# A change to a kernel

A Trainium2 kernel in raw Bass. Each change is traced through the code before it is run; then its result is given, and at the end why.

## The inputs

From the reference program:

~~~python
D_MODEL = 1024
BATCH = 1
SEQ = 256
DEPTH = 2
D_FF = 2816
A_HEADS = 8
A_KV_HEADS = 2
A_HEAD_DIM = 64
WINDOW = 128
A_BLOCK = 128
B_HEADS = 4
B_KEY_DIM = 128
B_VAL_DIM = 128
B_CHUNK = 64
C_HEADS = 16
C_Q_RANK = 256
C_KV_RANK = 256
C_NOPE = 64
C_ROPE = 32
C_V = 64
C_QBLOCK = 128
ROPE_THETA = 10000.0
LN_EPS = 1e-5
RMS_EPS = 1e-6
DEEPNORM_ALPHA = (2 * DEPTH) ** 0.25
DEEPNORM_BETA = (8 * DEPTH) ** -0.25
N_EVEN = (DEPTH + 1) // 2
N_ODD = DEPTH // 2
N_SUB = 3
A_Q_W = A_HEADS * A_HEAD_DIM
A_KV_W = A_KV_HEADS * A_HEAD_DIM
B_K_W = B_HEADS * B_KEY_DIM
B_V_W = B_HEADS * B_VAL_DIM
HYB_SPLITS = (A_Q_W, A_KV_W, A_KV_W, B_K_W, B_K_W, B_K_W, B_V_W, B_V_W)
HYB_IN = sum(HYB_SPLITS)
HYB_OUT = A_Q_W + B_V_W
MLA_DOWN = C_Q_RANK + C_KV_RANK + C_ROPE
F32 = jnp.float32
kernel_name = 'hybrid_swa_hgrn2_mla_macaron_deepnorm_adaln'
_drawn_inputs = setup_inputs
def setup_inputs(seed: int = 0) -> dict:
    key = jax.random.key(seed)
    ks = jax.random.split(key, 24)
    nrm = lambda k, shape, s: jax.random.normal(k, shape, F32) * s
    d = D_MODEL
    return {
        'x': nrm(ks[0], (BATCH, SEQ, d), 1.0),
        'c': nrm(ks[1], (BATCH, d), 1.0),
        'positions': jnp.broadcast_to(jnp.arange(SEQ, dtype=jnp.int32), (BATCH, SEQ)),
        'ada_w': nrm(ks[2], (DEPTH, d, N_SUB * 3 * d), 0.1 * d ** -0.5),
        'ada_b': nrm(ks[3], (DEPTH, N_SUB * 3 * d), 0.01),
        'ln_g': 1.0 + nrm(ks[4], (DEPTH, N_SUB, d), 0.01),
        'ln_b': nrm(ks[5], (DEPTH, N_SUB, d), 0.01),
        'ffn_w_gate': nrm(ks[6], (DEPTH, 2, d, D_FF), d ** -0.5),
        'ffn_w_up': nrm(ks[7], (DEPTH, 2, d, D_FF), d ** -0.5),
        'ffn_w_down': nrm(ks[8], (DEPTH, 2, D_FF, d), DEEPNORM_BETA * D_FF ** -0.5),
        'hyb_w_in': nrm(ks[9], (N_EVEN, d, HYB_IN), d ** -0.5),
        'hyb_w_out': nrm(ks[10], (N_EVEN, HYB_OUT, d), DEEPNORM_BETA * HYB_OUT ** -0.5),
        'attn_sink': nrm(ks[11], (N_EVEN, A_HEADS), 0.5),
        'hgrn_lb_logits': nrm(ks[12], (DEPTH + 1, B_K_W), 0.1),
        'hgrn_norm_w': 1.0 + nrm(ks[13], (N_EVEN, B_HEADS, B_VAL_DIM), 0.01),
        'mla_w_down': nrm(ks[14], (N_ODD, d, MLA_DOWN), d ** -0.5),
        'mla_q_norm': 1.0 + nrm(ks[15], (N_ODD, C_Q_RANK), 0.01),
        'mla_kv_norm': 1.0 + nrm(ks[16], (N_ODD, C_KV_RANK), 0.01),
        'mla_w_uq': nrm(ks[17], (N_ODD, C_Q_RANK, C_HEADS * (C_NOPE + C_ROPE)), C_Q_RANK ** -0.5),
        'mla_w_ukv': nrm(ks[18], (N_ODD, C_KV_RANK, C_HEADS * (C_NOPE + C_V)), C_KV_RANK ** -0.5),
        'mla_w_out': nrm(ks[19], (N_ODD, C_HEADS * C_V, d), DEEPNORM_BETA * (C_HEADS * C_V) ** -0.5),
    }
def setup_inputs(seed=0):
    import zlib
    import numpy as np
    out = dict(_drawn_inputs(seed))
    spreads = {}
    factors = {'ada_b': 6.899,
     'attn_sink': 8.0,
     'hgrn_lb_logits': 8.0,
     'hgrn_norm_w': 8.0,
     'mla_q_norm': 8.0,
     'mla_kv_norm': 8.0}
    for name, (base, spread) in spreads.items():
        noise = np.random.default_rng([zlib.crc32(name.encode()), seed]).standard_normal(out[name].shape)
        drawn = base * np.exp(spread * noise) if base else spread * noise
        out[name] = jnp.asarray(drawn.astype(out[name].dtype))
    for name, factor in factors.items():
        out[name] = (out[name] * factor).astype(out[name].dtype)
    return out
~~~

## The kernel

This version passes the check below. Parts that the changes do not touch are left out, as marked.

~~~python
import math
from contextlib import ExitStack
import numpy as np
import concourse.bass as bass
from concourse import mybir
F32 = mybir.dt.float32
F32R = mybir.dt.float32r
I32 = mybir.dt.int32
ALU = mybir.AluOpType
ACT = mybir.ActivationFunctionType
AX = mybir.AxisListType
P = 128
D = 1024
SEQ = 256
DFF = 2816
KD = D // P
NT = SEQ // P
# ... lines 18 to 25 left out
RING = 6
RAW = 3
SLOT = 2048
# ... lines 29 to 31 left out
def build(nc, A, out):
# ... lines 33 to 40 left out
    with ExitStack() as ctx:
        def sb(name, shape, dt=F32):
            return ctx.enter_context(nc.sbuf_tensor(name, shape, dt))
        def sem(name):
            return ctx.enter_context(nc.semaphore(name))
        w_raw = sb("w_raw", [P, RAW, SLOT])
        w_hi = sb("w_hi", [P, RING, SLOT], F32R)
        w_lo = sb("w_lo", [P, RING, SLOT], F32R)
        x = sb("x", [P, NT, D])
        hT_hi = sb("hT_hi", [P, KD, SEQ], F32R)
        hT_lo = sb("hT_lo", [P, KD, SEQ], F32R)
        gate_row = sb("gate_row", [P, D])
        spare_row = sb("spare_row", [P, D])
        c_row = sb("c_row", [P, D])
# ... lines 55 to 73 left out
        ada_raw = [arena[:, n:n + D] for n in (0, 1024, 2048, 4096, 5120, 6144)]
# ... lines 75 to 122 left out
        m_o = sb("m_o", [P, NT, D])
# ... lines 124 to 136 left out
        gate_dram = nc.dram_tensor("gate_scratch", (6, D), F32, kind="Internal").ap()
# ... lines 138 to 141 left out
        raw_full = [sem(f"raw_full{i}") for i in range(RAW)]
        hi_ready = sem("hi_ready")
        lo_ready = [sem(f"lo_ready{i}") for i in range(RING)]
        slot_free = [sem(f"slot_free{i}") for i in range(RING)]
        ada_full = [sem(f"ada_full{i}") for i in range(ADA_RING)]
        piece_done = sem("piece_done")
        consts_in = sem("consts_in")
        cond_in = sem("cond_in")
        cond_spread = sem("cond_spread")
# ... lines 151 to 156 stand in the diff
        head_f = sem("head_f")
        head_hi = sem("head_hi")
        head_h = sem("head_h")
        head_full = [sem(f"head_full{a}") for a in range(HEAD)]
        gate_col_ready = sem("gate_col_ready")
        gate_out = sem("gate_out")
        x_in = [sem(f"x_in{t}") for t in range(NT)]
        ident_ready = sem("ident_ready")
        cond_ready = sem("cond_ready")
        first_mods = sem("first_mods")
        mods_ready = sem("mods_ready")
        gate_ready = sem("gate_ready")
        gu_done = sem("gu_done")
        silu_done = sem("silu_done")
        hid_ready = sem("hid_ready")
        hid_tr = sem("hid_tr")
# ... lines 173 to 241 left out
        STAGE_PIECES = {0: (HEAD, 64), 2: (64, 100), 3: (100, 136), 5: (136, 144)}
# ... lines 243 to 249 left out
        def pieces_done(n):
            return n - sum(a < n for a in COLUMN)
        COLUMN = (1,)
        head_raw = [arena[:, n:n + D] for n in (7168, 8192, 9216)] + [gate_row[:, :]]
        head_raw += [m_o[:, h, :] for h in range(2)] + ada_raw
        head_raw += head_raw[0:4]
# ... lines 256 to 261 stand in the diff
            if s == 0 and i < BACK:
                return (Y[0][0], Y[0][1], Y[1][0], Y[1][1], G[0], G[1])[i]
            return G[i % 2]
        def up_slot(s, c, k):
            if s == 0 and c < 3:
                return c + 3 * (k // 4)
# ... lines 268 to 280 left out
            c, t = UNITS[i]
            if i < 17:
                return [] if t else [3 * (c + 1) + 1] if i else [3, 4]
            return {17: [30, 31], 18: [32], 19: [33]}.get(i, [])
        def pieces_of(s):
            if s not in STAGE_PIECES:
# ... lines 287 to 293 stand in the diff
            else:
                counts = [0 if i in (10, 17) else 4 if i == 11 else 2 for i in range(1, 20)]
            n = {}
            for i, count in enumerate(counts):
                n[1 + i] = range(a, a + count)
                a += count
# ... lines 300 to 307 left out
        FREES = {("proj", 3): 0, ("kT", 0): 2, ("proj", 6): 4, ("proj", 8): 6, ("A", 0): 8, ("A", 2): 10, ("A", 6): 12}
        def hybrid_plan():
# ... lines 310 to 313 left out
            yield from (("A", 0), ("M", 0), ("hi", 11), ("ln", 1), ("Y", 2), ("proj", 10), ("Z", 2), ("A", 1), ("O", 0),
                        ("M", 1), ("Y", 3), ("lo", 11), ("Z", 3), ("hi", 12), ("proj", 11), ("A", 2), ("O", 1), ("M", 2),
                        ("Y", 4))
            yield from attention_step(0, 8)
            yield from (("lo", 12), ("A", 3), ("O", 2), ("M", 3), ("Z", 4), ("Y", 5), ("hi", 13), ("proj", 12))
            yield from attention_step(1, 8)
            yield from (("O", 3), ("Z", 5), ("A", 4), ("M", 4), ("Y", 6))
            yield from attention_step(2, 8)
            yield from (("lo", 13), ("A", 5), ("O", 4), ("M", 5), ("Y", 7), ("hi", 14))
            yield from attention_step(3, 8)
            yield from (("Z", 6), ("Z", 7), ("proj", 13), ("hg", 0), ("hg", 1), ("A", 6), ("O", 5), ("M", 6))
            yield from attention_step(4, 8)
            yield from (("lo", 14), ("A", 7), ("O", 6), ("M", 7), ("hi", 15))
# ... lines 327 to 382 left out
        def mla_width(n):
            if n in (1, 2):
                return (7 * M_CQ, M_CQ)[n - 1]
            return (768, 1024)[(n + 1) % 2] if 3 <= n < MOUT else SLOT
# ... lines 387 to 389 left out
        def slot_size(j):
# ... lines 391 to 393 left out
            return SLOT
# ... lines 395 to 421 left out
            return (s - 1) * (len(quarters[0]) + len(quarters[1])) + t * len(quarters[0])
        def turned(k):
            n = k // 4 * 2 + k % 2
            return slice(n * P, (n + 1) * P)
        block = ctx.enter_context(nc.Block())
# ... lines 427 to 439 stand in the diff
                if a < HEAD:
                    if a >= 12:
                        piece_used(a - 12)
                    sp.dma_start(head_raw[a], A["ada_w"][s, n]).then_inc(head_full[a], 16)
                    return
                piece_used(a - ADA_RING if a - ADA_RING >= HEAD else 6 + a % ADA_RING)
                sp.dma_start(ada_raw[a % ADA_RING], A["ada_w"][s, n]).then_inc(ada_full[a % ADA_RING], 16)
            def piece_used(a):
                if a in COLUMN:
                    sp.wait_ge(piece_col, COLUMN.index(a) + 1)
                else:
                    sp.wait_ge(piece_done, pieces_done(a + 1))
            def first_half(q, c):
                j, h = 3 * (q // 2) + c, q % 2
                if j >= RAW and h == 0:
                    sp.wait_ge(lo_half, j - RAW + 1)
                elif j >= RAW:
# ... lines 457 to 467 stand in the diff
                    first, end = STAGE_PIECES[s]
                    ahead = 2 if s == last_sub else ADA_RING
                    def behind_lo(n):
                        if base[s] + n + RAW < ALL_SLOTS:
                            load(base[s] + n + RAW)
                    def behind_piece(a):
# ... lines 474 to 488 stand in the diff
                        behind_piece(first + 4)
                    else:
                        if s != 3:
                            sp.wait_ge(n_ready, 2 * s)
                        for a in range(first, min(first + ahead, end)):
                            ada_piece(a)
                    pieces = pieces_of(s)
                    for i in range(BACK if s == 0 else 0, 20):
                        if i == 18:
                            behind_lo(31)
# ... lines 499 to 501 left out
                        for n in mid_slots(i):
                            behind_lo(n)
                        if i == 0:
                            behind_lo(2)
                        for n in end_slots(i):
                            if n != 31:
                                behind_lo(n)
                        for a in todo[2:]:
                            behind_piece(a)
                    behind_lo(34)
                else:
                    if kind == "mla":
                        with nc.allow_non_contiguous_dma(reason="few words"):
                            for v, w in enumerate((A["mla_q_norm"], A["mla_kv_norm"])):
                                sp.dma_start(norm_col[:, 2 * v:2 * v + 2], w[0].rearrange("(k p) -> p k", p=P))\
                                    .then_inc(mla_in, 16)
                    for j in range(base[s] + RAW + 2, base[s + 1] + RAW + 2):
                        load(j)
            sp.wait_ge(x_ready, 2 * last_sub + 1)
            sp.dma_start(out[0, 0:P, :], x[:, 0, :]).then_inc(out_done, 16)
            for half in range(2):
                c = slice(half * 512, half * 512 + 512)
                sp.wait_ge(x_ready, 2 * last_sub + 2 + half)
                sp.dma_start(out[0, P:2 * P, c], x[:, 1, c]).then_inc(out_done, 16)
            sp.wait_ge(out_done, 48)
        @block.gpsimd
        def _(pool):
# ... lines 529 to 532 left out
            def gate_load(s):
                if s > 0:
                    pool.wait_ge(n_ready, 2 * s)
                pool.wait_ge(gate_out, 16 * (s + 1))
                pool.dma_start(gate_row[:, :], gate_dram[s:s + 1, :].broadcast_to([P, D])).then_inc(gate_ready, 16)
            step(nc.gpsimd.memset(ident[:, :], 0.0))
            step.wait()
            nc.gpsimd.affine_select(out=ident[:, :], in_=ident[:, :], compare_op=ALU.not_equal, fill=1.0,
                                    base=0, pattern=[[-1, P]], channel_multiplier=1).then_inc(ident_ready, 1)
# ... lines 542 to 551 stand in the diff
                    if subs[s][0] == "hyb":
                        pool.wait_ge(o_ready, 4)
                    elif subs[s][0] == "mla":
                        pool.wait_ge(o_ready, O0 + 4)
                    if s > 0:
                        pool.wait_ge(x_ready, 2 * s)
                    for v, w in enumerate((A["ln_g"], A["ln_b"])):
                        pool.dma_start(ln_rows[:, v, :], w[l, sub:sub + 1, :].broadcast_to([P, D]))\
# ... lines 560 to 567 left out
            for s, (kind, _, _) in enumerate(subs):
# ... lines 569 to 574 left out
                if kind == "hyb":
# ... lines 576 to 578 left out
                    pool.dma_start(pos_row, A["positions"].broadcast_to([P, SEQ])).then_inc(mix_in, 16)
                    with nc.allow_non_contiguous_dma(reason="256 words"):
                        pool.dma_start(pos_col[:, :], A["positions"][0].rearrange("(t p) -> p t", p=P))\
                            .then_inc(mix_in, 16)
                    pool.dma_start(sink_cols[:, :], A["attn_sink"].broadcast_to([P, 8])).then_inc(mix_in, 16)
# ... lines 584 to 598 left out
                    for stage, m in hybrid_plan():
# ... lines 600 to 611 left out
                        elif stage == "hg" and m == 1:
                            pool.wait_ge(hA_done, 7)
                            pool.dma_start(norm_row, A["hgrn_norm_w"].rearrange("o h n -> o (h n)").broadcast_to([P, 512]))\
# ... lines 615 to 634 left out
                                                    neg_half[:, 0:1].broadcast_to([P, 2]), ALU.pow).then_inc(rms_ready, 1)
                ln_tail(s)
        @block.scalar
        def _(act):
            def split_hi(j0, parts=(0, 1)):
                if j0 >= ALL_SLOTS:
# ... lines 641 to 649 stand in the diff
                        act.wait_ge(proj_done, P0 + free_by_piece(old))
# ... lines 651 to 659 stand in the diff
                if t == 0:
                    act.wait_ge(mods_ready, s)
                act.wait_ge(h_ready, 4 * u)
                own, other = entry_count(ENTRY_ACT, s, t), entry_count(ENTRY_DVE, s, t)
                for q in range(4):
                    if q in ENTRY_ACT[t]:
# ... lines 666 to 676 left out
                    nc.scalar.activation(hT_hi[:, 2 * q:2 * q + 2, t * P:(t + 1) * P],
                                         scratch[:, q * 256:q * 256 + 256].rearrange("p (k n) -> p k n", k=2), ACT.Copy)\
                        .then_inc(h_hi_ready, 1)
            def attention_exp(m):
                act.wait_ge(s_max, m + 1)
                for a in range(2):
# ... lines 683 to 695 stand in the diff
                    act.wait_ge(raw_first[j], 16)
                else:
                    act.wait_ge(raw_full[j % RAW], 16 * (j // RAW + 1))
                part = slice(h * SLOT // 2, (h + 1) * SLOT // 2)
# ... lines 700 to 705 stand in the diff
                else:
                    act.wait_ge(n_tr, 4)
                for t in range(NT):
                    area, n = (scratch, scratch2)[t], 2 * q + t + 1
                    for k in (2 * q, 2 * q + 1):
                        op = nc.scalar.activation(area[:, k * P:(k + 1) * P], first_block(t, k), ACT.Identity,
                                                  bias=mod_B[:, 0, k:k + 1], scale=mod_G[:, 0, k:k + 1])
                    op.then_inc(head_f, 1)
                    act.wait_ge(head_f, n)
                    op = nc.scalar.activation(hT_hi[:, 2 * q:2 * q + 2, t * P:(t + 1) * P],
                                              area[:, 2 * q * P:(2 * q + 2) * P].rearrange("p (k n) -> p k n", k=2), ACT.Copy)
                    if q < 3:
# ... lines 718 to 724 stand in the diff
                    def silu(i):
                        act.wait_ge(gu_done, ffn_units[s] + i + 1)
                        if s == 0 and 2 <= i < BACK:
                            act.wait_ge(hid_ready, i - 1)
                        nc.scalar.activation(sg[:, i % 2, :], unit_bank(s, i)[:, 0:CW], ACT.Silu).then_inc(silu_done, 1)
                    def take_hi(i):
# ... lines 731 to 743 stand in the diff
                            silu(i)
                            take_hi(i - 1)
                            split_hi(5 + i)
                        take_hi(5)
                        split_hi(11)
                    for i in range(BACK if s == 0 else 0, LAST + 1):
                        silu(i)
                        if i == 0:
                            enter(s, 1)
                        for n in mid_slots(i):
                            split_hi(base[s] + n)
                        if i == 20:
                            split_hi(base[s] + 34)
                        take_hi(i)
                        for n in end_slots(i):
                            split_hi(base[s] + n)
                if kind == "mla":
                    for stage, m in mla_plan():
                        if stage == "enter":
                            enter(s, 1)
                        elif stage in ("split", "hi"):
                            split_hi(base[s] + m[0], m[1:])
# ... lines 766 to 771 left out
                        elif stage in ("kv_out", "cq_out"):
# ... lines 773 to 776 left out
                            nc.scalar.activation(c_nat[:, t, M_FIRST[v]:M_FIRST[v] + width], bank[:, 0:width], ACT.Copy)                                .then_inc(c_out, 1)
                            nc.scalar.activation(bank[:, 256:512] if v else cq_square[t], bank[:, 0:256], ACT.Square,
                                                 accum_out=ssq[:, 2 * t + v:2 * t + v + 1]).then_inc(proj_read, 1)
                        elif stage == "cn":
# ... lines 781 to 784 left out
                            for n in range(2):
                                k = 2 * v + n
                                op = nc.scalar.activation(hT_hi[:, k, t * P:(t + 1) * P], c_bank(t, v)[:, n * P:(n + 1) * P],
                                                          ACT.Copy, scale=norm_col[:, k:k + 1])
                            op.then_inc(c_hi, 1)
                        elif stage == "uq":
# ... lines 791 to 796 left out
                            nc.scalar.activation(q_nat[:, t, :, :], mla_bank(stage, m)[:, 0:384].rearrange("p (h n) -> p h n", h=4),
                                                 ACT.Copy, scale=rms[:, 2 * t:2 * t + 1]).then_inc(proj_read, 1)
                        elif stage == "ukv":
# ... lines 800 to 807 left out
                            nc.scalar.activation(k_nat[:, t, :, 0:64], kv[:, :, 0:64], ACT.Copy, scale=own)
                            nc.scalar.activation(v_nat[g][:, t, :].rearrange("p (h n) -> p h n", h=4), kv[:, :, 64:128],
                                                 ACT.Copy, scale=own).then_inc(proj_read, 1)
# ... lines 811 to 821 left out
                        elif stage == "V":
# ... lines 823 to 825 left out
                            for a in range(2):
                                h = 4 * g + 2 * p + a
                                op = nc.scalar.activation(m_o[:, t, h * 64:h * 64 + 64], banks[5][:, a * 64:a * 64 + 64],
                                                          ACT.Copy, scale=rden[:, m % 4, a:a + 1])
                            op.then_inc(o_att, 1)
                        elif stage == "owin":
# ... lines 832 to 835 left out
                            nc.scalar.activation(hT_hi[:, 4 * half:4 * half + 4, t * P:(t + 1) * P],
                                                 banks[6 + t][:, :].rearrange("p (k n) -> p k n", k=4), ACT.Copy)\
                                .then_inc(o_hi, 1)
                if kind == "hyb":
                    for stage, m in hybrid_plan():
# ... lines 841 to 843 left out
                        elif stage in ("split", "hi"):
                            split_hi(base[s] + m)
# ... lines 846 to 851 left out
                        elif stage == "proj" and m < 13:
# ... lines 853 to 856 left out
                            if g == 0:
                                kk = bank[:, 0:128].rearrange("p (g n) -> p g n", g=2)
                                for c in range(2):
                                    nc.scalar.activation(k_dup[:, t, :, c * 64:c * 64 + 64], kk, ACT.Copy)
                                op = nc.scalar.activation(va[:, t, :], bank[:, 128:256], ACT.Copy)
                            elif g == 1:
                                op = nc.scalar.activation(hv[:, t, :], bank[:, :], ACT.Copy)
# ... lines 864 to 867 left out
                            elif g == 5:
                                op = nc.scalar.activation(qT[:, 2 * t:2 * t + 2, :], pair, ACT.Copy, scale=0.125)
                            else:
                                op = nc.scalar.activation(hg_gate[0], bank[:, :], ACT.Copy)
# ... lines 872 to 898 left out
                        elif stage == "P":
# ... lines 900 to 902 left out
                            nc.scalar.activation(win_pT[:, m % 2, :], banks[4][:, :], ACT.Copy).then_inc(pT_ready, 1)
                        elif stage == "V":
# ... lines 905 to 907 left out
                            for a in range(2):
                                h = 2 * p + a
                                op = nc.scalar.activation(o_win[:, t, h * 64:h * 64 + 64],
                                                          banks[1][:, a * 64:a * 64 + 64], ACT.Copy,
# ... lines 912 to 916 left out
                        elif stage == "hT":
                            act.wait_ge(o_tr, m + 2)
                            nc.scalar.activation(hT_hi[:, 4:8, m * P:(m + 1) * P],
                                                 banks[6 + m][:, :].rearrange("p (k n) -> p k n", k=4), ACT.Copy)\
                                .then_inc(o_hi, 1)
                        elif stage == "owin":
                            act.wait_ge(o_tr, OWIN[m] + 1)
                            nc.scalar.activation(hT_hi[:, 0:4, m * P:(m + 1) * P],
                                                 banks[(5, 2)[m]][:, :].rearrange("p (k n) -> p k n", k=4), ACT.Copy)\
                                .then_inc(o_hi, 1)
                if s < last_sub:
                    enter(s + 1, 0)
                    split_hi(base[s + 1] + 2)
        @block.vector
        def _(dve):
            step = Count(dve, dve_step)
            def split_lo(j0, parts=(0, 1)):
                if j0 >= ALL_SLOTS:
                    return
# ... lines 936 to 942 stand in the diff
            def ada_piece(a):
                if a < HEAD:
                    dve.wait_ge(head_full[a], 16)
                else:
                    dve.wait_ge(ada_full[a % ADA_RING], 16 * ((a - HEAD) // ADA_RING + 1))
                raw = head_raw[a] if a < HEAD else ada_raw[a % ADA_RING]
                nc.vector.scalar_tensor_tensor(out=raw, in0=raw, scalar=1.0, in1=c_row[:, :], op0=ALU.mult, op1=ALU.mult,
                                               accum_out=mod_col[:, a:a + 1]).then_inc(piece_done, 1)
                s, n = divmod(a, PIECES)
                if s > 0 and n == HEAD - 1:
                    mods(s)
                if n == PIECES - 1:
                    gate_cols(s)
# ... lines 956 to 992 left out
                norm(s, 1, None if early else lambda: entry_lo(s + 1, 0, 3))
            def of_pieces(tile, s, first, count, each=1):
                return tile[:, s * PIECES + first:s * PIECES + first + (count - 1) * each + 1:each]
            ada_bias = cols[:, 108:252]
            def mods_of_first(q):
# ... lines 998 to 1003 stand in the diff
                    nc.vector.scalar_tensor_tensor(out=mod_G[:, 0, 1:2], in0=of_pieces(mod_col, 0, 3, 1), scalar=1.0,
                                                   in1=of_pieces(ada_bias, 0, 3, 1), op0=ALU.add, op1=ALU.add)
                else:
                    nc.vector.scalar_tensor_tensor(out=mod_G[:, 0, j], in0=of_pieces(mod_col, 0, 4 * q + 1, 2, 2), scalar=1.0,
                                                   in1=of_pieces(ada_bias, 0, 4 * q + 1, 2, 2), op0=ALU.add, op1=ALU.add)
                nc.vector.tensor_tensor(mod_B[:, 0, j], of_pieces(mod_col, 0, 4 * q, 2, 2),
                                        of_pieces(ada_bias, 0, 4 * q, 2, 2), ALU.add).then_inc(first_mods, 1)
            def split_lo_half(q, c):
                j, h = 3 * (q // 2) + c, q % 2
                dve.wait_ge((hi_half, hi_ready)[h], j + 1)
                part = slice(h * SLOT // 2, (h + 1) * SLOT // 2)
                nc.vector.tensor_tensor(w_lo[:, j, part], w_raw[:, j % RAW, part], w_hi[:, j, part].bitcast(F32), ALU.subtract)\
                    .then_inc((lo_half, lo_ready[j])[h], 1)
# ... lines 1017 to 1365 left out
                        t, half = m
                        out_lo(O0 + 2 * half + t, 4 * half, banks[6 + t], t)
            def out_lo(n, k0, bank, t):
                dve.wait_ge(o_hi, n + 1)
                hi = hT_hi[:, k0:k0 + 4, t * P:(t + 1) * P]
                nc.vector.tensor_tensor(hT_lo[:, k0:k0 + 4, t * P:(t + 1) * P],
# ... lines 1372 to 1378 stand in the diff
                mods_of_first(q)
                split_lo_half(q, 0)
                for t in range(NT):
                    area = (scratch, scratch2)[t]
                    if q < 3:
                        dve.wait_ge(head_hi, 2 * q + t + 1)
                    else:
                        dve.wait_ge(h_hi_ready, 4 * t + 4)
                    op = nc.vector.tensor_tensor(hT_lo[:, 2 * q:2 * q + 2, t * P:(t + 1) * P],
                                                 area[:, 2 * q * P:(2 * q + 2) * P].rearrange("p (k n) -> p k n", k=2),
                                                 hT_hi[:, 2 * q:2 * q + 2, t * P:(t + 1) * P].bitcast(F32), ALU.subtract)
                    if q < 3:
# ... lines 1391 to 1398 stand in the diff
                    def hidden(i):
                        dve.wait_ge(silu_done, ffn_units[s] + i + 1)
                        if s == 0 and 2 <= i < BACK:
                            dve.wait_ge(hid_tr, i - 1)
                        nc.vector.tensor_tensor(hid[:, i % 2, :], sg[:, i % 2, :], unit_bank(s, i)[:, CW:2 * CW], ALU.mult)\
                            .then_inc(hid_ready, 1)
                    def take_lo(i):
                        dve.wait_ge(fT_hi_ready, ffn_units[s] + i + 1)
                        nc.vector.tensor_tensor(fT_lo[:, i % 2, :], T[i % 2][:, 0:CW], fT_hi[:, i % 2, :].bitcast(F32),
                                                ALU.subtract).then_inc(fT_ready, 1)
# ... lines 1409 to 1415 stand in the diff
                        take_lo(0)
# ... lines 1417 to 1422 stand in the diff
                        for i in (4, 5):
                            hidden(i)
                            take_lo(i - 1)
                            split_lo(5 + i)
                            ada_piece(first + i - 2)
                        take_lo(5)
                        split_lo(11)
                        ada_piece(first + 4)
                    for i in range(BACK if s == 0 else 0, 20):
# ... lines 1432 to 1438 left out
                        for a in todo[:2]:
                            ada_piece(a)
# ... lines 1441 to 1450 left out
                        for a in todo[2:]:
                            ada_piece(a)
# ... lines 1453 to 1478 left out
        def _(pe):
# ... lines 1480 to 1492 left out
            def slot_wait(j0):
                pe.wait_ge(lo_ready[j0 % RING], j0 // RING + 1)
            def freed(j0):
                return slot_free[j0 % RING]
            def owed(s):
                return freed(base[s] - 1) if s > 0 else None
            def out_project(s, i, t, slots, rows, inputs, qs=(0, 1)):
# ... lines 1500 to 1505 left out
                def part(q, half):
                    k, w = 2 * rows[i] + q, slice(q * D + half * 512, q * D + half * 512 + 512)
                    tok = slice(t * P, (t + 1) * P)
                    return product(out_banks(s, t)[half][:, :], hT_hi[:, k, tok], hT_lo[:, k, tok], w_hi[:, j0 % RING, w],
                                   w_lo[:, j0 % RING, w], i == 0 and q == 0, i == 3 and q == 1)
# ... lines 1511 to 1525 left out
            def mla(s):
                for stage, m in mla_plan():
# ... lines 1528 to 1531 left out
                    elif stage in ("kv", "cq"):
# ... lines 1533 to 1535 left out
                        for k in range(KD):
# ... lines 1537 to 1545 left out
                            mm = product(bank[:, 0:width], hT_hi[:, k, tok], hT_lo[:, k, tok],
                                         w_hi[:, j0 % RING, w], w_lo[:, j0 % RING, w], k == 0, k == KD - 1,
                                         owed(s) if (stage, t, k) == ("kv", 0, 0) else None)
                        mm.then_inc(proj_done, 1)
                    elif stage in M_SLOT:
# ... lines 1551 to 1564 left out
                        for k in range(2):
                            w, tok = slice(k * width, (k + 1) * width), slice(t * P, (t + 1) * P)
                            mm = product(bank[:, 0:width], hT_hi[:, 2 * v + k, tok], hT_lo[:, 2 * v + k, tok],
                                         w_hi[:, j0 % RING, w], w_lo[:, j0 % RING, w], k == 0, k == 1)
# ... lines 1569 to 1625 left out
                    elif stage == "owin":
# ... lines 1627 to 1632 left out
                        for k in range(4):
                            c = (4 * half + k) * P
                            mm = nc.tensor.transpose(banks[6 + t][:, k * P:(k + 1) * P], m_o[:, t, c:c + P], ident[:, :])
# ... lines 1636 to 1643 left out
            def hybrid(s):
                for stage, m in hybrid_plan():
# ... lines 1646 to 1648 left out
                    b = m % 2 if stage in ("A", "O", "S", "P") else None
# ... lines 1650 to 1653 left out
                    elif stage == "proj":
                        g, t = PIECE[m]
                        width = HG[g][1]
                        per = SLOT // width
# ... lines 1658 to 1660 left out
                        if g in HG_T:
                            for h in range(2):
                                for k in range(KD):
# ... lines 1664 to 1667 left out
                                    mm = product(bank[:, h * SEQ:(h + 1) * SEQ], w_hi[:, j0 % RING, w], w_lo[:, j0 % RING, w],
# ... lines 1669 to 1672 left out
                        else:
                            for k in range(KD):
# ... lines 1675 to 1681 left out
                                mm = product(bank[:, 0:width], hT_hi[:, k, tok], hT_lo[:, k, tok], w_hi[:, j0 % RING, w],
                                             w_lo[:, j0 % RING, w], k == 0, k == KD - 1, frees if k == 0 else None)
# ... lines 1684 to 1695 left out
                    elif stage == "A":
# ... lines 1697 to 1701 left out
                        first, second = slice(0, 64), slice(64, 128)
# ... lines 1703 to 1709 left out
                        if m < 4:
                            block_of(first, slice(64, 128), kend[0], qdec[1])
                            block_of(first, slice(256, 384), kend[0], q_far[b][:, 0:128])
                            block_of(second, slice(256, 320), kend[1], qdec[2])
                            block_of(second, slice(320, 384), kend[1], q_far[b][:, 128:192])
                            mm = block_of(first, slice(192, 256), kend[2], qdec[3])
                        else:
                            block_of(second, slice(128, 192), kend[3], qdec[2])
                            block_of(second, slice(256, 384), kend[3], q_far[b][:, 64:192])
                            block_of(first, slice(320, 384), kend[2], qdec[1])
                            block_of(first, slice(256, 320), kend[2], q_far[b][:, 0:64])
# ... lines 1721 to 1781 left out
                        mm.then_inc(o_tr, 1)
                    elif stage == "out":
                        i, t, *q = m
                        if m == (0, 0):
                            pe.wait_ge(proj_read, 14)
                        out_project(s, i, t, HOUT, range(4), {0: OWIN[t] + 1, 2: t + 2}, q or (0, 1))
# ... lines 1788 to 1795 stand in the diff
                    mm.then_inc(head_tr, 1)
                else:
                    mm.then_inc(n_tr, 2)
            def column():
                pe.wait_ge(cond_col, 1)
                pe.wait_ge(head_full[1], 16)
# ... lines 1802 to 1805 left out
            def up_quarter(q, i, frees=None):
# ... lines 1807 to 1813 left out
                if t == 0:
                    if q % 2 == 0:
                        pe.wait_ge(lo_half, j0 + 1)
                    else:
                        slot_wait(j0)
                for k in (2 * q, 2 * q + 1):
                    w = slice((k % 4) * 512, (k % 4 + 1) * 512)
                    tok = slice(t * P, (t + 1) * P)
                    mm = product(unit_bank(0, i)[:, :], hT_hi[:, k, tok], hT_lo[:, k, tok], w_hi[:, j0, w], w_lo[:, j0, w],
# ... lines 1823 to 1836 left out
            for s, (kind, _, _) in enumerate(subs):
                if kind == "ffn":
                    def up(i):
                        c, t = UNITS[i]
                        for k in range(KD):
# ... lines 1842 to 1851 left out
                            mm = product(G[i % 2][:, :], hT_hi[:, k, tok], hT_lo[:, k, tok],
                                         w_hi[:, j0 % RING, w], w_lo[:, j0 % RING, w], k == 0, k == KD - 1,
# ... lines 1854 to 1863 left out
                    def down(i, halves=(0, 1), frees=None):
# ... lines 1865 to 1870 left out
                        for half in halves:
                            for q in range(2):
                                w = slice(q * D + half * 512, q * D + half * 512 + 512)
                                mm = product(Y[t][half][:, :], fT_hi[:, i % 2, q * P:(q + 1) * P],
                                             fT_lo[:, i % 2, q * P:(q + 1) * P], w_hi[:, j0 % RING, w],
                                             w_lo[:, j0 % RING, w], c == 0 and q == 0, c == NCH - 1 and q == 1,
# ... lines 1877 to 1922 left out
def _laid_out(inputs):
    n = DEPTH * N_SUB
    def pieces(a):
        a = a.reshape(n, 3, D, -1)
# ... lines 1927 to 1930 left out
    def ffn(l, half, ahead=0):
        gate, up, down = (np.asarray(inputs[f"ffn_w_{k}"])[l, half] for k in ("gate", "up", "down"))
        chunks = []
        for c in range(0, DFF, CW):
            both = np.concatenate([gate[:, c:c + CW], up[:, c:c + CW]], axis=1)
            chunks.append((tiles(both[:D // 2]), tiles(both[D // 2:]), tiles(down[c:c + CW])))
# ... lines 1937 to 1940 left out
    def columns(a, c, width):
        rows = SLOT // width * P
        return (tiles(a[r:r + rows, c:c + width]) for r in range(0, a.shape[0], rows))
    def hybrid():
        for c, width in ((512, 256), (2304, 512), (768, 512), (1280, 512), (1792, 512), (0, 512), (2816, 512)):
            yield from columns(np.asarray(inputs["hyb_w_in"])[0], c, width)
        yield from columns(np.asarray(inputs["hyb_w_out"])[0], 0, D)
    def latent():
# ... lines 1949 to 1956 left out
        yield from columns(np.asarray(inputs["mla_w_out"])[0], 0, D)
    slots = [*ffn(0, 0, 3), *hybrid(), *ffn(0, 1), *ffn(1, 0), *latent(), *ffn(1, 1)]
    packed = np.zeros((len(slots), P, SLOT), np.float32)
    for j, slot in enumerate(slots):
        packed[j, :, :slot.shape[1]] = slot
    w = np.asarray(inputs["ada_w"]).reshape(DEPTH, D, N_SUB * 3, D).transpose(0, 2, 3, 1)
# ... lines 1963 to 1966 left out
    ada[0, 1] = ada[0, 1].reshape(P, KD, P).transpose(2, 1, 0).reshape(P, D)
    return {**inputs, "ada_w": ada, "w": packed, "cols": np.concatenate(rows).T}
def kernel(**inputs):
# ... lines 1970 to 1980 left out
    out = nc.dram_tensor("out_0_dram", (1, SEQ, D), F32, kind="ExternalOutput").ap()
# ... lines 1982 to 1984 left out
~~~

## The check

Each version is built for the chip and then run in the instruction-level simulator with its race detector on. The run must end, and the outputs must be finite and agree with the reference within bounds. A version can fail by a data race, a semaphore race, a deadlock, NaN or inf, wrong values, a read of memory that it has not written, or a refusal by the build. The simulator fills memory that was never written with NaN and refuses most reads of bytes that still belong to an earlier tile.

## Change 1, to the kernel above

~~~diff
--- before.py
+++ after.py
@@ -151,6 +151,7 @@
         cond_col = sem("cond_col")
         piece_col = sem("piece_col")
         raw_first = [sem(f"raw_first{j}") for j in range(6)]
+        raw_apart = sem("raw_apart")
         hi_half = sem("hi_half")
         lo_half = sem("lo_half")
         head_tr = sem("head_tr")
@@ -256,6 +257,9 @@
         def first_block(t, k):
             n = (2 * t + k % 2) * P
             return T[1][:, n:n + P]
+        APART = 6
+        def raw_of(j):
+            return m_o.rearrange("p t n -> p (t n)") if j == APART else w_raw[:, j % RAW, :]
         def units_of(s):
             return FIRST_UNITS if s == 0 else UNITS
         def unit_bank(s, i):
@@ -287,7 +291,7 @@
                 return {}
             a, end = STAGE_PIECES[s]
             if s == 0:
-                counts = [0, 0, 0, 0, 0] + [3] * 9 + [4] + [3] * 4
+                counts = [0, 0, 0, 0, 0] + [3, 4] * 5 + [3, 1, 2, 2]
                 a += 5
             elif s == 5:
                 counts = [1] * KD
@@ -427,13 +431,15 @@
         @block.sync
         def _(sp):
             def load(j):
-                if j >= RAW:
+                if j == APART + RAW:
+                    sp.wait_ge(lo_ready[APART - RAW], 1)
+                elif j >= RAW:
                     sp.wait_ge(lo_ready[(j - RAW) % RING], (j - RAW) // RING + 1)
                 n = slot_size(j) // 2
                 for h in range(2):
                     load_half(j, h, n, raw_full[j % RAW])
             def load_half(j, h, n, full):
-                sp.dma_start(w_raw[:, j % RAW, h * n:h * n + n], A["w"][j, :, h * n:h * n + n]).then_inc(full, 16)
+                sp.dma_start(raw_of(j)[:, h * n:h * n + n], A["w"][j, :, h * n:h * n + n]).then_inc(full, 16)
             sp.dma_start(spare_row[0:1, :], A["c"]).then_inc(cond_in, 16)
             def ada_piece(a):
                 s, n = divmod(a, PIECES)
@@ -457,11 +463,17 @@
                     sp.wait_ge(lo_ready[j - RAW], 1)
                 load_half(j, h, SLOT // 2, (raw_first[j], raw_full[j % RAW])[h])
             for q in range(4):
-                for n in (1, 0, 2) if q == 0 else (0, 1, 2):
-                    ada_piece(4 * q + n)
-                first_half(q, 0)
-                ada_piece(4 * q + 3)
-                first_half(q, 1)
+                if q == 0:
+                    for n in (1, 0, 2, 3):
+                        ada_piece(n)
+                    first_half(0, 0)
+                    first_half(0, 1)
+                else:
+                    for n in range(3):
+                        ada_piece(4 * q + n)
+                    first_half(q, 0)
+                    first_half(q, 1)
+                    ada_piece(4 * q + 3)
                 first_half(q, 2)
             for s, (kind, l, half) in enumerate(subs):
                 if kind == "ffn":
@@ -474,15 +486,20 @@
                         if a + ahead < end:
                             ada_piece(a + ahead)
                     if s == 0:
-                        ada_piece(first)
-                        ada_piece(first + 1)
-                        for c in range(3):
-                            load(6 + c)
-                            ada_piece(first + 2 + c)
-                        ada_piece(first + 5)
+                        piece_used(5)
+                        for h in range(2):
+                            load_half(APART, h, SLOT // 2, raw_apart)
+                        for j in (7, 8):
+                            sp.wait_ge(lo_half, j - 2)
+                            load_half(j, 0, SLOT // 2, raw_full[j % RAW])
+                        for j in (7, 8):
+                            sp.wait_ge(lo_ready[j - RAW], 1)
+                            load_half(j, 1, SLOT // 2, raw_full[j % RAW])
+                        for n in range(3):
+                            ada_piece(first + 2 * n)
+                            ada_piece(first + 2 * n + 1)
+                            load(9 + n)
                         behind_piece(first)
-                        for n in (6, 7, 8):
-                            behind_lo(n)
                         for n in range(3):
                             behind_piece(first + 1 + n)
                             behind_lo(9 + n)
@@ -542,10 +559,12 @@
             nc.gpsimd.memset(neg_half[:, :], -0.5).then_inc(ident_ready, 1)
             nc.gpsimd.memset(scratch[0:1, 0:P], 1.0).then_inc(ident_ready, 1)
             pool.dma_start(cols[:, :], A["cols"]).then_inc(consts_in, 16)
-            pool.dma_start(x[:, 1, :], A["x"][0, P:2 * P, :]).then_inc(x_in[1], 16)
+            pool.dma_start(x[:, 1, 0:2 * P], A["x"][0, P:2 * P, 0:2 * P]).then_inc(x_in[1], 16)
             for n in range(16):
                 op = nc.gpsimd.memset(freq[:, n:n + 1], float(np.float32(10000.0) ** np.float32(-n / 16)))
             op.then_inc(freq_ready, 1)
+            pool.wait_ge(cond_ready, 1)
+            pool.dma_start(x[:, 1, 2 * P:D], A["x"][0, P:2 * P, 2 * P:D]).then_inc(x_in[1], 16)
             def ln_tail(s):
                 def rows():
                     l, sub = divmod(s, N_SUB)
@@ -641,9 +660,12 @@
                     return
                 n = slot_size(j0)
                 if parts == (1,):
-                    nc.scalar.activation(w_hi[:, j0 % RING, n // 2:n], w_raw[:, j0 % RAW, n // 2:n], ACT.Copy).then_inc(hi_ready, 1)
+                    nc.scalar.activation(w_hi[:, j0 % RING, n // 2:n], raw_of(j0)[:, n // 2:n], ACT.Copy).then_inc(hi_ready, 1)
                     return
-                act.wait_ge(raw_full[j0 % RAW], 32 * (j0 // RAW))
+                if j0 == APART:
+                    act.wait_ge(raw_apart, 32)
+                else:
+                    act.wait_ge(raw_full[j0 % RAW], 32 * (j0 // RAW - (j0 % RAW == APART % RAW)))
                 if j0 >= RING:
                     old = j0 - RING
                     if free_by_piece(old):
@@ -651,9 +673,9 @@
                     else:
                         act.wait_ge(slot_free[old % RING], sum(not free_by_piece(j) for j in range(old % RING, old + 1, RING)))
                 if parts == (0,):
-                    nc.scalar.activation(w_hi[:, j0 % RING, 0:n // 2], w_raw[:, j0 % RAW, 0:n // 2], ACT.Copy)
+                    nc.scalar.activation(w_hi[:, j0 % RING, 0:n // 2], raw_of(j0)[:, 0:n // 2], ACT.Copy)
                     return
-                nc.scalar.activation(w_hi[:, j0 % RING, 0:n], w_raw[:, j0 % RAW, 0:n], ACT.Copy).then_inc(hi_ready, 1)
+                nc.scalar.activation(w_hi[:, j0 % RING, 0:n], raw_of(j0)[:, 0:n], ACT.Copy).then_inc(hi_ready, 1)
             def enter(s, t):
                 u = 2 * s + t
                 act.wait_ge(n_tr, 2 * u + 1)
@@ -683,13 +705,14 @@
                     op = nc.scalar.activation(win_s[:, m % 2, a, :], win_s[:, m % 2, a, :], ACT.Exp,
                                               bias=neg_max[:, m % 2, a:a + 1], accum_out=den[:, m % 4, a:a + 1])
                 op.then_inc(s_exp, 1)
-            act.dma_start(x[:, 0, :], A["x"][0, 0:P, :]).then_inc(x_in[0], 16)
+            act.dma_start(x[:, 0, 0:2 * P], A["x"][0, 0:P, 0:2 * P]).then_inc(x_in[0], 16)
             act.wait_ge(cond_spread, 1)
             for half in range(2):
                 op = nc.scalar.activation(c_row[:, half * 512:half * 512 + 512], G[half][:, :], ACT.Silu)
             op.then_inc(cond_ready, 1)
             act.wait_ge(consts_in, 16)
             nc.scalar.activation(cond[:, :], cond[:, :], ACT.Silu).then_inc(cond_col, 1)
+            act.dma_start(x[:, 0, 2 * P:D], A["x"][0, 0:P, 2 * P:D]).then_inc(x_in[0], 16)
             def split_hi_half(q, c):
                 j, h = 3 * (q // 2) + c, q % 2
                 if h == 0:
@@ -700,6 +723,8 @@
                 nc.scalar.activation(w_hi[:, j, part], w_raw[:, j % RAW, part], ACT.Copy).then_inc((hi_half, hi_ready)[h], 1)
             for q in range(4):
                 split_hi_half(q, 0)
+                if q > 0:
+                    split_hi_half(q, 1)
                 act.wait_ge(first_mods, q + 1)
                 if q < 3:
                     act.wait_ge(head_tr, 2 * q + 2)
@@ -718,7 +743,8 @@
                         op.then_inc(head_hi, 1)
                     else:
                         op.then_inc(h_hi_ready, 4)
-                split_hi_half(q, 1)
+                    if q == 0 and t == 0:
+                        split_hi_half(q, 1)
                 split_hi_half(q, 2)
             for s, (kind, _, _) in enumerate(subs):
                 if kind == "ffn":
@@ -731,13 +757,14 @@
                         act.wait_ge(hid_tr, ffn_units[s] + i + 1)
                         nc.scalar.activation(fT_hi[:, i % 2, :], T[i % 2][:, 0:CW], ACT.Copy).then_inc(fT_hi_ready, 1)
                     if s == 0:
-                        for i in range(2):
-                            silu(i)
-                            split_hi(6 + i)
+                        split_hi(6)
+                        silu(0)
+                        silu(1)
+                        split_hi(7)
+                        split_hi(8)
                         take_hi(0)
                         silu(2)
                         take_hi(1)
-                        split_hi(8)
                         silu(3)
                         take_hi(2)
                         for i in (4, 5):
@@ -936,7 +963,7 @@
                 dve.wait_ge(hi_ready, j0 + 1)
                 n = slot_size(j0)
                 c = slice(parts[0] * n // 2, (parts[-1] + 1) * n // 2)
-                op = nc.vector.tensor_tensor(w_lo[:, j0 % RING, c], w_raw[:, j0 % RAW, c], w_hi[:, j0 % RING, c].bitcast(F32),
+                op = nc.vector.tensor_tensor(w_lo[:, j0 % RING, c], raw_of(j0)[:, c], w_hi[:, j0 % RING, c].bitcast(F32),
                                              ALU.subtract)
                 if parts[-1] == 1:
                     op.then_inc(lo_ready[j0 % RING], 1)
@@ -998,6 +1025,7 @@
                 j = slice(2 * q, 2 * q + 2)
                 dve.wait_ge(piece_done, pieces_done(4 * q + 4))
                 if q == 0:
+                    dve.wait_ge(consts_in, 16)
                     dve.wait_ge(piece_col, 1)
                     nc.vector.scalar_tensor_tensor(out=mod_G[:, 0, 0:1], in0=T[0][:, 0:1], scalar=1.0,
                                                    in1=of_pieces(ada_bias, 0, 1, 1), op0=ALU.add, op1=ALU.add)
@@ -1372,7 +1400,6 @@
                                         bank[:, :].rearrange("p (k n) -> p k n", k=4), hi.bitcast(F32),
                                         ALU.subtract).then_inc(o_ready, 1)
             dve.wait_ge(cond_ready, 1)
-            dve.wait_ge(consts_in, 16)
             for q in range(4):
                 for a in (0, 2, 3) if q == 0 else range(4 * q, 4 * q + 4):
                     ada_piece(a)
@@ -1391,8 +1418,7 @@
                         op.then_inc(head_h, 1)
                     else:
                         op.then_inc(h_ready, 4)
-                split_lo_half(q, 1)
-                split_lo_half(q, 2)
+                    split_lo_half(q, 1 + t)
             for s, (kind, _, _) in enumerate(subs):
                 if kind == "ffn":
                     pieces = pieces_of(s)
@@ -1409,7 +1435,6 @@
                     if s == 0:
                         first = STAGE_PIECES[0][0]
                         hidden(0)
-                        ada_piece(first)
                         split_lo(6)
                         hidden(1)
                         split_lo(7)
@@ -1417,6 +1442,7 @@
                         hidden(2)
                         take_lo(1)
                         split_lo(8)
+                        ada_piece(first)
                         hidden(3)
                         take_lo(2)
                         ada_piece(first + 1)
@@ -1788,8 +1814,10 @@
             def enter_first(q, t):
                 if q == 0:
                     pe.wait_ge(x_in[t], 16)
-                elif t == 0:
-                    pe.wait_ge(head_f, 2 * q)
+                else:
+                    pe.wait_ge(x_in[t], 32)
+                    if t == 0:
+                        pe.wait_ge(head_f, 2 * q)
                 for k in (2 * q, 2 * q + 1):
                     mm = nc.tensor.transpose(first_block(t, k), x[:, t, k * P:(k + 1) * P], ident[:, :])
                 if q < 3:
~~~

### Trace

1. Hunks in order.
 - A semaphore `raw_apart` is added.
 - `raw_of` puts the raw data of slot 6 in `m_o`; all other slots stay in `w_raw[:, j % 3]`.
 - The stage-0 piece counts change.
 - `load` and `load_half` use `raw_of`; `load(9)` gets its own wait.
 - The order of the head loads changes.
 - The prologue of stage 0 loads slot 6 on `raw_apart`, and slots 7 and 8 by halves on `raw_full[1]` and `raw_full[2]`.
 - Both tiles of `x` are loaded as two DMAs each, on `x_in[t]`.
 - `split_hi` and `split_lo` use `raw_of`, and `split_hi` new counts.
 - ACT and DVE reorder their half splits, and `consts_in` on DVE moves into `mods_of_first`.
 - The first `split_hi` calls and `ada_piece(first)` move.
 - PE waits `x_in[t]` at 16 for q = 0 and at 32 afterwards.

2. Piece counts. The old list sums to 27 + 4 + 12 = 43, the new one to 35 + 3 + 1 + 2 + 2 = 43. Both have 19 entries. Stage 0 runs from HEAD to 64, and 43 + 5 = 48 gives HEAD = 16, which agrees with `head_raw` (12 + 4 entries). Closed.

3. Does slot 6 overwrite live data in `m_o`? `m_o` is [128, 2, 1024], so the rearranged view is [128, 2048], one whole slot. Its earlier tenants are pieces 4 and 5 (`head_raw[4]`, `head_raw[5]`). SP runs `piece_used(5)`, which is `piece_done >= pieces_done(6)` = 5. DVE processes 0, 2, 3, 4, 5 in that order, piece 1 being the column, so the fifth increment is piece 5. The load is ordered after both readers. ACT waits `raw_apart >= 32`, the sum of both halves, before it reads. Closed.

4. Do the counts of `raw_full` still add up? Slots 0 to 5 put only their second half there. `raw_full[0]`: slots 0 and 3 give 32, slot 6 gives nothing, slot 9 gives 32, total 64; `split_hi(9)` waits 32 * (3 - 1) = 64. `raw_full[1]`: slots 1 and 4 give 32, slot 7 gives 32; `split_hi(7)` waits 64. The final totals agree. `load(9)` waits `lo_ready[3] >= 1`, the end of slot 3, the last tenant of `w_raw[:, 0]`. Closed for totals; intermediate values remain.

5. Can an intermediate wait on `raw_full[1]` be met by the wrong DMA? In q = 3 SP issues slot 4's second half on `raw_full[1]`, then piece 15, then slot 5's second half, then slot 6. After that comes `sp.wait_ge(lo_half, j - 2)`, which is `lo_half >= 5` for j = 7, then `load_half(7, 0, ..., raw_full[1])`. The fifth `lo_half` increment is `split_lo_half(2, 1)`, the first half of slot 4, in q = 2. So the bytes of that half are free to overwrite.
 ACT consumes slot 4's second half in `split_hi_half(3, 1)`, in q = 3, waiting `raw_full[1] >= 32`. Nothing makes SP wait for that consumption before it issues slot 7's first half. The increments are slot 1 (16), slot 4 second half (16) and slot 7 first half (16). The 32 can therefore be reached by slots 1 and 7, or by a mix of single engine increments, while slot 4 is partly unlanded. The Trainium skill's DMA page states that two in-flight DMAs sharing one semaphore can satisfy the earlier wait with the later one's increments, and that completion is not FIFO per issuing engine. The same holds for slots 5 and 8 on `raw_full[2]` (`lo_half >= 6`). The removed code had `load(7)` wait `lo_ready[4] >= 1`, after consumption of all of slot 4, so the hole is new.

6. Is `x_in` similar? ACT issues columns 0:256 of `x[:, 0]` on `x_in[0]` first. It then waits `cond_spread` and `consts_in`, and issues columns 256:1024 on the same `x_in[0]`. Neither wait in between is on `x_in[0]`: `consts_in` comes from the `cols` DMA on the Pool queue, and `cond_spread` belongs to the conditioning row. PE's `enter_first(0, 0)` waits `x_in[0] >= 16` and transposes columns 0:256.
 With both DMAs in flight, 16 can consist of increments from both, so the wait does not prove the first 256 columns landed. Tile 1 on the Pool queue repeats this, with only `cond_ready` in between. A wait hidden in the omitted PE lines could not fix it unless `cond_spread` or `cond_ready` followed an `x_in` wait. The printed first user of `x_in` is `enter_first`, which in q = 0 is the reader itself. The wait at 32 for q >= 1 is the full total and is sound.

7. Deadlock in the half splits? ACT in q = 0 does c = 0, then t = 0, then c = 1, then t = 1, then c = 2. DVE does c = 0, t = 0, c = 1, t = 1, c = 2, so each DVE wait follows an ACT step that ACT reaches first. For q = 1 to 3 ACT does c = 0 and 1 before `first_mods`; these need only raw loads and, on SP, earlier lo splits and, for q = 3, the use of pieces 0 to 2, from q = 0: slot 4's first half needs `lo_half >= 2`, from q = 0. No cycle.

8. Does moving `split_hi(6..8)` close a cycle? Slots 6 to 8 reuse ring places 0 to 2, which `up_slot` assigns to k < 4, finished by q = 1. The exact release lines are partly left out, but the printed slot use gives no dependence on `silu`. SP gives slots 7 and 8 both halves before `ada_piece(16)`, and DVE takes piece 16 after `split_lo(8)`, which matches. `load(10)` waits `lo_ready[1] >= 2`, slot 7's split, and `load(11)` slot 8's; DVE completes both before it needs pieces 18 to 21. Closed.

9. `consts_in` on DVE. `mods_of_first(0)` waits it before reading `ada_bias`. The pieces before it read only `head_raw` and `c_row`, the latter covered by `cond_ready`. Closed.

10. Weighing. No overwrite, wrong total or cycle appeared. What remains is semaphores whose intermediate values different in-flight DMAs can meet: `x_in[0]` and `x_in[1]` at 16 first, then `raw_full[1]` and `raw_full[2]` at 32. The sharing is present on every schedule, though stale bytes would appear only on some, so a race detector should object before any value comparison. The doubt is whether it credits same-queue DMAs with ordered completion, which the skill denies. The forecast is a semaphore race, met first at `x_in`.

Verdict before the run: it fails with a semaphore race (chance of passing: 23 in 100).

### Result

The version failed with a semaphore race.

~~~text
SemaphoreRace: Activation (I-1016) increments semaphore 159:x_in0 from 16 to 32 and is not ordered after PE (I-4606)'s wait for it >= 16, which can be met by Activation (I-1010) (incremented it to 16) and also by this update: on hardware the wait may pass after either.
~~~

## Trying a fix

Step 6 found it: Activation's second DMA of `x` raises `x_in0` from 16 to 32 beside PE's wait for 16; tile 1 matches. Step 5's slip with slots 7 and 8 on `raw_full` needs the same repair: a semaphore apart for each later load.

~~~diff
--- before.py
+++ after.py
@@ -152,5 +152,5 @@
         piece_col = sem("piece_col")
         raw_first = [sem(f"raw_first{j}") for j in range(6)]
-        raw_apart = sem("raw_apart")
+        raw_apart = [sem(f"raw_apart{i}") for i in range(RAW)]
         hi_half = sem("hi_half")
         lo_half = sem("lo_half")
@@ -163,4 +163,5 @@
         gate_out = sem("gate_out")
         x_in = [sem(f"x_in{t}") for t in range(NT)]
+        x_late = [sem(f"x_late{t}") for t in range(NT)]
         ident_ready = sem("ident_ready")
         cond_ready = sem("cond_ready")
@@ -489,11 +490,11 @@
                         piece_used(5)
                         for h in range(2):
-                            load_half(APART, h, SLOT // 2, raw_apart)
+                            load_half(APART, h, SLOT // 2, raw_apart[0])
                         for j in (7, 8):
                             sp.wait_ge(lo_half, j - 2)
-                            load_half(j, 0, SLOT // 2, raw_full[j % RAW])
+                            load_half(j, 0, SLOT // 2, raw_apart[j - APART])
                         for j in (7, 8):
                             sp.wait_ge(lo_ready[j - RAW], 1)
-                            load_half(j, 1, SLOT // 2, raw_full[j % RAW])
+                            load_half(j, 1, SLOT // 2, raw_apart[j - APART])
                         for n in range(3):
                             ada_piece(first + 2 * n)
@@ -565,5 +566,5 @@
             op.then_inc(freq_ready, 1)
             pool.wait_ge(cond_ready, 1)
-            pool.dma_start(x[:, 1, 2 * P:D], A["x"][0, P:2 * P, 2 * P:D]).then_inc(x_in[1], 16)
+            pool.dma_start(x[:, 1, 2 * P:D], A["x"][0, P:2 * P, 2 * P:D]).then_inc(x_late[1], 16)
             def ln_tail(s):
                 def rows():
@@ -663,8 +664,8 @@
                     nc.scalar.activation(w_hi[:, j0 % RING, n // 2:n], raw_of(j0)[:, n // 2:n], ACT.Copy).then_inc(hi_ready, 1)
                     return
-                if j0 == APART:
-                    act.wait_ge(raw_apart, 32)
+                if j0 < APART + RAW:
+                    act.wait_ge(raw_apart[j0 - APART], 32)
                 else:
-                    act.wait_ge(raw_full[j0 % RAW], 32 * (j0 // RAW - (j0 % RAW == APART % RAW)))
+                    act.wait_ge(raw_full[j0 % RAW], 32 * (j0 // RAW - 1))
                 if j0 >= RING:
                     old = j0 - RING
@@ -713,5 +714,5 @@
             act.wait_ge(consts_in, 16)
             nc.scalar.activation(cond[:, :], cond[:, :], ACT.Silu).then_inc(cond_col, 1)
-            act.dma_start(x[:, 0, 2 * P:D], A["x"][0, 0:P, 2 * P:D]).then_inc(x_in[0], 16)
+            act.dma_start(x[:, 0, 2 * P:D], A["x"][0, 0:P, 2 * P:D]).then_inc(x_late[0], 16)
             def split_hi_half(q, c):
                 j, h = 3 * (q // 2) + c, q % 2
@@ -1816,5 +1817,5 @@
                     pe.wait_ge(x_in[t], 16)
                 else:
-                    pe.wait_ge(x_in[t], 32)
+                    pe.wait_ge(x_late[t], 16)
                     if t == 0:
                         pe.wait_ge(head_f, 2 * q)
~~~

PE's two waits on each tile now have one DMA each. Slots 6, 7 and 8 reach 32 on their own semaphores, so slots 4 and 5 keep `raw_full` to themselves until slots 10 and 11. Those loads follow the low splits of 7 and 8. Slot 9 reaches 32 + 32 = 64, which matches `32 * (9 // 3 - 1)`. The risk is a count in a left-out line or a second fault that the early stop hid. Chance of passing: 82 in 100.

The patched version passed the check.

The pass confirms that the `x_in` message is gone and that the recounted waits agree with their totals; the patched version was not run on a chip. The patch cures the fault: the split loads and early halves stay as the change made them, at the price of four more semaphores. No run tested the `raw_apart` hunks alone, so the pass does not prove that slots 7 and 8 needed them.

## Why change 1 failed

A wait for a count is safe from a later increment ordered after the wait, or after the increments that it counted. The second load of each tile is ordered after neither: no wait between the two loads follows the landing of the first or PE's wait. The lines that raise `cond_spread` are left out, so for tile 0 this rests on the message. The message does not name tile 1. Its second load waits only for `cond_ready`, which ACT raises before it issues I-1016, and PE waits for tile 1 after tile 0, so the same finding covers it. This rule decides the case, and step 5's DMA page agrees. Before the change each tile came in one DMA, so 16 meant the whole tile.

A chip could be harmed too: PE could transpose stale columns. Not run on a chip.

The trace in hindsight. The forecast was right, and step 6 decided it. The counts hold: 43 pieces, five increments before slot 6, 64 for slots 7 and 9. Step 10's doubt, whether DMAs of one queue are credited with ordered completion, is settled: both DMAs are on ACT and the checker objected. Step 5's `raw_full` hazard is likely real, but the run stopped at `x_in0`, and the patched version removed both together, so no run shows it alone. Step 8 leaned partly on left-out release lines for slots 6 to 8, and said so; the pass of the patched version bears it out.

To carry over. When two DMAs raise the same semaphore and a consumer waits for only the first one's count, check that the second is issued after that wait has passed or after the first has landed, or give it its own semaphore.
